# A change to a kernel

A Trainium2 kernel in Tile. Each change is traced through the code before it is run; then its result is given, and at the end why.

## The inputs

From the reference program:

~~~python
D_MODEL = 1024
BATCH = 1
SEQ = 1024
DEPTH = 1
DSA_PATTERNS = ((128, 1), (512, 4), (2048, 16))
DSA_GROUPS = 3
DSA_HEADS = 8
DSA_HEAD_DIM = 64
DSA_WIDTH = DSA_HEADS * DSA_HEAD_DIM
DSA_BLOCK = 128
ROPE_THETA = 10000.0
GDN_HEADS = 8
GDN_KEY_DIM = 64
GDN_VAL_DIM = 64
GDN_K_WIDTH = GDN_HEADS * GDN_KEY_DIM
GDN_V_WIDTH = GDN_HEADS * GDN_VAL_DIM
GDN_CONV = 4
GDN_CHUNK = 64
NORM_EPS = 1e-6
IN_SIZES = (
    DSA_GROUPS * 3 * DSA_WIDTH,
    DSA_WIDTH,
    2 * GDN_K_WIDTH + GDN_V_WIDTH,
    GDN_V_WIDTH,
    GDN_HEADS,
    GDN_HEADS,
    D_MODEL,
    D_MODEL,
)
IN_WIDTH = sum(IN_SIZES)
kernel_name = 'hybrid_dilated_attn_gated_deltanet_block'
_drawn_inputs = setup_inputs
def setup_inputs(seed: int = 0) -> dict:
    key = jax.random.key(seed)
    ks = jax.random.split(key, 12)
    f32 = jnp.float32
    x = jax.random.normal(ks[0], (BATCH, SEQ, D_MODEL), f32)
    norm_w = 1.0 + 0.05 * jax.random.normal(ks[1], (DEPTH, D_MODEL), f32)
    w_in = jax.random.normal(ks[2], (DEPTH, D_MODEL, IN_WIDTH), f32) * D_MODEL ** -0.5
    conv_w = jax.random.normal(ks[3], (DEPTH, GDN_CONV, 2 * GDN_K_WIDTH + GDN_V_WIDTH), f32) * GDN_CONV ** -0.5
    a_log = jnp.log(jax.random.uniform(ks[4], (DEPTH, GDN_HEADS), f32, 1.0, 16.0))
    dt_bias = 0.5 * jax.random.normal(ks[5], (DEPTH, GDN_HEADS), f32)
    gdn_norm_w = 1.0 + 0.05 * jax.random.normal(ks[6], (DEPTH, GDN_VAL_DIM), f32)
    w_up_a = jax.random.normal(ks[7], (DEPTH, DSA_WIDTH, D_MODEL), f32) * DSA_WIDTH ** -0.5
    w_up_b = jax.random.normal(ks[8], (DEPTH, GDN_V_WIDTH, D_MODEL), f32) * GDN_V_WIDTH ** -0.5
    w_out = jax.random.normal(ks[9], (DEPTH, D_MODEL, D_MODEL), f32) * D_MODEL ** -0.5
    final_norm_w = 1.0 + 0.05 * jax.random.normal(ks[10], (D_MODEL,), f32)
    return {'x': x, 'norm_w': norm_w, 'w_in': w_in, 'conv_w': conv_w, 'a_log': a_log,
            'dt_bias': dt_bias, 'gdn_norm_w': gdn_norm_w, 'w_up_a': w_up_a, 'w_up_b': w_up_b,
            'w_out': w_out, 'final_norm_w': final_norm_w}
def setup_inputs(seed=0):
    import zlib
    import numpy as np
    out = dict(_drawn_inputs(seed))
    spreads = {}
    factors = {'gdn_norm_w': 3.654}
    for name, (base, spread) in spreads.items():
        noise = np.random.default_rng([zlib.crc32(name.encode()), seed]).standard_normal(out[name].shape)
        drawn = base * np.exp(spread * noise) if base else spread * noise
        out[name] = jnp.asarray(drawn.astype(out[name].dtype))
    for name, factor in factors.items():
        out[name] = (out[name] * factor).astype(out[name].dtype)
    return out
~~~

## The kernel

This version passes the check below. Parts that the changes do not touch are left out, as marked.

~~~python
from contextlib import ExitStack
import numpy as np
import concourse.bass as bass
import concourse.tile as tile
from concourse import mybir
from concourse._compat import with_exitstack
F32 = mybir.dt.float32
F16 = mybir.dt.float16
BF16 = mybir.dt.bfloat16
AF = mybir.ActivationFunctionType
ALU = mybir.AluOpType
AX = mybir.AxisListType
PSUM = bass.MemoryType.PSUM
S = 1024
D = 1024
KT = 8
EPS = 1e-6
H_SCALE = 16.0
W_SCALE = 256.0
P_SCALE = 1.0 / (H_SCALE * W_SCALE)
NEG = -1.0e30
U_ATT = 0
U_GDN = 18
U_Z = 24
U_GATE = 28
N_UNITS = 36
RUNS = 32
SOLVE_LATER = 1500
FETCH = (8, 14)
ATT_LEAD = 6
ATT_PACE = (2, 2, 1)
ATT_PACE_LAST = (2, 1, 1)
V_LAG = 14
K_LAG = 4
Q_LAG = 10
PACE = (3, 2, 3)
OB_LAG = 12
MERGE_LAG = 1
T0 = 2
M_LAG = 12
def att_unit(g, hs, what):
    return U_ATT + (g * 2 + hs) * 3 + what
def gdn_unit(hb, what):
    return U_GDN + hb * 3 + what
@with_exitstack
def hybrid_block(ctx: ExitStack, tc: tile.TileContext, A, dbg=None):
    nc = tc.nc
    V, SC, PE, GP = nc.vector, nc.scalar, nc.tensor, nc.gpsimd
    def dump(name, ap):
        if dbg and name in dbg:
            nc.sync.dma_start(out=dbg[name], in_=ap)
    def STT(out, in0, scalar, in1, op0, op1, eng=None):
        (eng or V).scalar_tensor_tensor(out, in0, scalar, in1, op0=op0, op1=op1)
    def TT(out, in0, in1, op, eng=None):
        (eng or V).tensor_tensor(out, in0, in1, op)
    ctx.enter_context(tc.manual_schedule(engines={nc.tensor.engine}))
    base = ctx.enter_context(tc.tile_pool(name="base", bufs=1))
    ps = ctx.enter_context(tc.tile_pool(name="ps", bufs=1, space=PSUM))
    def bank(tag, bufs):
        return ps.tile([128, 512], F32, name=f"ps_{tag}", tag=tag, bufs=bufs)
    start = [ctx.enter_context(ExitStack()) for _ in range(2)]
    wst = ctx.enter_context(tc.tile_pool(name="wst", bufs=1))
    sp = start[0].enter_context(tc.tile_pool(name="start", bufs=1))
    spr = start[1].enter_context(tc.tile_pool(name="startr", bufs=1, side="right"))
    xt = sp.tile([128, 4, D], F32, name="xt")
    xs = {i: spr.tile([128, KT, 256], F32, name=f"xs{i}") for i in (2, 3)}
    nwr = spr.tile([128, D], F32, name="nwr")
    def load_xt(t, c):
        cs = slice(512 * c, 512 * c + 512)
        nc.sync.dma_start(out=xt[:, t, cs], in_=A["x"][t * 128:t * 128 + 128, cs])
    def load_x(i):
        for c in range(2):
            nc.sync.dma_start(out=xs[i][:, 4 * c:4 * c + 4], in_=A["xT"][i - 2, :, 4 * c:4 * c + 4])
# ... lines 74 to 76 left out
    cons = base.tile([128, A["cons"].shape[1]], F32, name="cons")
    nc.sync.dma_start(out=cons[:, :128 + KT], in_=A["cons"][:, :128 + KT])
    off = [0]
    def part(n):
        off[0] += n
        return cons[:, off[0] - n:off[0]]
# ... lines 83 to 94 left out
    hide_b = base.tile([128, 64], BF16, name="hide_b")
    ident_b = base.tile([128, 128], BF16, name="ident_b")
    cw = base.tile([128, 12, 4], F32, name="cw")
    epsc = base.tile([128, 1], F32, name="epsc")
    V.memset(epsc, EPS)
    onec = base.tile([128, 1], F32, name="onec")
    V.memset(onec, 1.0)
    h_hi = base.tile([128, KT, S], F16, name="h_hi", tag="h_hi")
    h_lo = base.tile([128, KT, S], F16, name="h_lo", tag="h_lo")
    nw16 = base.tile([128, KT], F32, name="nw16")
    V.tensor_scalar(nw16, normw, H_SCALE, None, op0=ALU.mult)
    first = base.tile([128, 1], F32, name="first")
    SC.activation(first, epsc, AF.Sqrt)
    def load_w(src, c, n=256, eng=None):
        st = wst.tile([128, 4, n], F32, name="wstage", tag="wstage", bufs=2)
        (eng or nc.gpsimd).dma_start(out=st, in_=src[:, 4 * c:4 * c + 4])
        return st
    def w_hi(st, hi, c):
        SC.activation(hi[:, 4 * c:4 * c + 4], st, AF.Copy, scale=W_SCALE)
    def w_lo(st, hi, lo, c):
        STT(lo[:, 4 * c:4 * c + 4], st, W_SCALE, hi[:, 4 * c:4 * c + 4], ALU.mult, ALU.subtract)
    def unit_tiles():
        return [wst.tile([128, KT, 256], F16, name=n, tag=n, bufs=2) for n in ("whi", "wlo")]
    def mm3_steps(out, w, mov, ks=range(KT), first=True, last=True):
        wh, wl = w
        mh, ml = mov
        ks = list(ks)
        for i, k in enumerate(ks):
            PE.matmul(out, lhsT=wh(k), rhs=mh(k), start=first and i == 0, stop=False, skip_group_check=True)
            PE.matmul(out, lhsT=wh(k), rhs=ml(k), start=False, stop=False, skip_group_check=True)
            PE.matmul(out, lhsT=wl(k), rhs=mh(k), start=False, stop=last and i == len(ks) - 1,
                      skip_group_check=True)
            yield
    def mm3(*a, **kw):
        for _ in mm3_steps(*a, **kw):
            pass
    def proj(w, ct, hf, out):
        hi, lo = w
        p = bank("mm", 3)
        cs, ts = slice(ct * 128, ct * 128 + 128), slice(hf * 512, hf * 512 + 512)
        n = 0
        for _ in mm3_steps(p, (lambda k: hi[:, k, cs], lambda k: lo[:, k, cs]),
                           (lambda k: h_hi[:, k, ts], lambda k: h_lo[:, k, ts])):
            n += 1
            if n == KT:
                out(p)
            yield
    class Feed:
        def __init__(self):
            self.units, self.done, self.cur, self.late, self.now = [], set(), None, [], 0
            self.w, self.fetched = {}, []
        def add(self, name, src, gen):
            self.units.append((name, src, gen))
        def later(self, n, fn):
            self.late.append((self.now + n, fn))
        def split(self, st, hi, lo, c):
            w_hi(st, hi, c)
            w_lo(st, hi, lo, c)
        def fetch(self, src, tiles, at):
            for c in range(2):
                with tc.high_priority():
                    st = load_w(src, c)
                if at:
                    self.later(at[c], lambda st=st, c=c: self.split(st, *tiles, c))
                else:
                    self.split(st, *tiles, c)
        def prefetch(self, i, at):
            if i < len(self.units) and i not in self.w:
                self.w[i] = unit_tiles()
                self.fetch(self.units[i][1], self.w[i], at)
# ... lines 165 to 184 left out
        def tick(self, n, limit=None):
            for _ in range(n):
                if limit in self.done or not self.step():
                    break
        def until(self, name):
            while name not in self.done:
                assert self.step()
        def run(self, main, limit=None):
            for n in main:
                self.tick(n, limit)
    feed = Feed()
    rr = base.tile([128, 8], F32, name="rr")
    diag = base.tile([128, 2, 128], F32, name="diag", tag="diag", bufs=1)
    def add_squares(i, acc, c):
        eng = GP
        for k in (4 * c, 4 * c + 2):
            dst = acc if k == 0 else sp.tile([128, 2, 256], F32, name="sq", tag="sq", bufs=2)
            SC.activation(dst, xs[i][:, k:k + 2], AF.Square)
            if k:
                TT(acc, acc, dst, ALU.add, eng)
        if c:
            TT(acc[:, 0], acc[:, 0], acc[:, 1], ALU.add, eng)
    def new_acc(i):
        return xt[:, i, 0:512].rearrange("p (a b) -> p a b", a=2)
    def rstd(i, acc):
        pr = bank("G", 2)
        for tt in range(2):
            PE.matmul(pr[:, tt:tt + 1], lhsT=acc[:, 0, tt * 128:tt * 128 + 128], rhs=ones[:, 0:1],
                      start=(tt == 0), stop=True, skip_group_check=True)
        r = rr[:, 2 * i:2 * i + 2]
        SC.activation(r, pr[:, 0:2], AF.Sqrt, bias=epsc, scale=1.0 / D)
        V.reciprocal(r, r)
        TT(diag, ident[:, None, :].to_broadcast([128, 2, 128]), r[:, :, None].to_broadcast([128, 2, 128]), ALU.mult)
    def spread(i):
        pb = bank("G", 2)
        PE.matmul(pb[:, :256], lhsT=ones, rhs=diag.rearrange("p a b -> p (a b)"), start=True, stop=True)
        return pb
    def scale_x(i, pb, c, eng=None):
        for k in range(4 * c, 4 * c + 4):
            x = xs[i][:, k]
            STT(x, x, nw16[:, k:k + 1], pb[:, :256], ALU.mult, ALU.mult, eng)
    def split_h(i, c, n=4):
        for k in range(4 * c, 4 * c + 4, n):
            x, hl = xs[i][:, k:k + n], [h[:, k:k + n, i * 256:i * 256 + 256] for h in (h_hi, h_lo)]
            SC.copy(hl[0], x)
            TT(hl[1], x, hl[0], ALU.subtract)
    def quarter(p, w, ct, i):
        cs, ts = slice(ct * 128, ct * 128 + 128), slice(i * 256, i * 256 + 256)
        mm3(p[:, i % 2 * 256:i % 2 * 256 + 256], (lambda k: w[0][:, k, cs], lambda k: w[1][:, k, cs]),
            (lambda k: h_hi[:, k, ts], lambda k: h_lo[:, k, ts]), first=(i % 2 == 0))
    def rstd_rows(t):
        for c in range(2):
            junk = sp.tile([128, 2, 256], F32, name="sq", tag="sq", bufs=2).rearrange("p a b -> p (a b)")
            SC.activation(junk, xt[:, t, 512 * c:512 * c + 512], AF.Square, accum_out=ss[:, 2 * t + c:2 * t + c + 1])
        s0, s1 = ss[:, 2 * t:2 * t + 1], ss[:, 2 * t + 1:2 * t + 2]
        SC.activation(s0, s0, AF.Identity, bias=epsc, scale=1.0 / D)
        SC.activation(s1, s1, AF.Sqrt, bias=s0, scale=1.0 / D)
        V.reciprocal(s1, s1)
    def scale_rows(t):
        for c in range(2):
            x, n = xt[:, t, 512 * c:512 * c + 512], nwr[:, 512 * c:512 * c + 512]
            STT(x, x, ss[:, 2 * t + 1:2 * t + 2], n, ALU.mult, ALU.mult)
    def turn_rows(t):
        pts = [bank("G", 2), bank("G", 2)]
        for k in range(KT):
            PE.transpose(pts[k // 4][:, k % 4 * 128:k % 4 * 128 + 128], xt[:, t, 128 * k:128 * k + 128], ident)
        return pts
    def split_rows(t, pts, cs=(0, 1)):
        for c in cs:
            p = pts[c].rearrange("p (k n) -> p k n", k=4)
            hi, lo = [h[:, 4 * c:4 * c + 4, t * 128:t * 128 + 128] for h in (h_hi, h_lo)]
            SC.activation(hi, p, AF.Copy, scale=H_SCALE)
            STT(lo, p, H_SCALE, hi, ALU.mult, ALU.subtract)
    def rows_product(ps_, w, t, c):
        ts = slice(t * 128, t * 128 + 128)
        for a, b in ((0, h_hi), (0, h_lo), (1, h_hi)):
            for ct in range(2):
                for k in range(4 * c, 4 * c + 4):
                    PE.matmul(ps_[ct][:, ts], lhsT=w[a][:, k, ct * 128:ct * 128 + 128], rhs=b[:, k, ts],
                              start=(a == 0 and b is h_hi and t == 0 and k == 0), stop=(a == 1 and k == KT - 1),
                              skip_group_check=True)
    src = [A["w"][att_unit(2, 0, i)] for i in range(2)]
# ... lines 267 to 278 left out
    ss = base.tile([128, 8], F32, name="ss0")
# ... lines 280 to 346 left out
    o4 = ctx.enter_context(tc.tile_pool(name="o4", bufs=1))
    oT = {}
    def new_oT(br, ct, pool):
        oT[br, ct] = pool.tile([128, S], F32, name=f"oT{br}{ct}", tag=f"oT{br}", bufs=5)
# ... lines 351 to 355 left out
    kp = kp_.enter_context(tc.tile_pool(name="keys", bufs=1, side="right"))
    kT = [kp.tile([128, 16, 64], F32, name=f"kT{c}") for c in range(4)]
    att = ctx.enter_context(ExitStack())
    ap = att.enter_context(tc.tile_pool(name="att", bufs=1, side="right"))
    ropex = ctx.enter_context(ExitStack())
    ropex.enter_context(tc.tile_pool(name="gap", bufs=1)).tile([128, 512], F32, name="gap")
    rp = ropex.enter_context(tc.tile_pool(name="rope", bufs=1))
    tabs = rp.tile([128, 2, S], F32, name="tabs")
    nc.sync.dma_start(out=tabs, in_=A["tabs"])
    amask = ap.tile([128, 384], F32, name="amask")
    nc.sync.dma_start(out=amask, in_=A["amask"])
    DIL = (1, 4, 8)
    def rope_evict(p, ct, offset=None):
        with tc.high_priority(offset=offset):
            x = rp.tile([128, 512], F32, name="rx", tag=f"rx{ct}", bufs=2)
            SC.copy(x, p)
        return x
    def rope_half(g, pt, hf, ab, offset=0):
        d = DIL[g]
        ts = slice(hf * 512, hf * 512 + 512)
        with tc.high_priority(offset=offset):
            cos, sin = tabs[:, 0, ts], tabs[:, 1, ts]
            for n, (u, v, op) in (("A", (0, 1, ALU.subtract)), ("B", (1, 0, ALU.add))):
                t1 = rp.tile([128, 512], F32, name="rt1", tag="rt1", bufs=1)
                t2 = rp.tile([128, 512], F32, name="rt2", tag="rt2", bufs=1)
                TT(t1, ab[u], cos, ALU.mult)
                TT(t2, ab[v], sin, ALU.mult)
                o = rp.tile([128, 512], F32, name="ro", tag="ro", bufs=2)
# ... lines 384 to 390 left out
    def rope_out(pt, pieces):
        with tc.high_priority():
            for name, dst in pieces:
                for hd in range(4):
                    for o in dst(hd):
                        nc.sync.dma_start(out=o, in_=pt[name][32 * hd:32 * hd + 32])
    def rope_tiles():
        return {n: rp.tile([128, S], F16, name=f"pc{n}", tag=f"pc{n}", bufs=1) for n in ("Ah", "Al", "Bh", "Bl")}
# ... lines 399 to 404 left out
                def out(p):
                    ab.append(rope_evict(p, len(ab)))
                    if len(ab) == 2:
                        rope_half(g, pt, hf, ab)
                        if hf == 1:
                            rope_out(pt, pieces)
# ... lines 411 to 413 left out
    def rope_first(g, ws, pieces):
        pts = [rope_tiles(), {}]
        for n in "AB":
            both = ap.tile([128, 2, S], F16, name=f"pk{n}", tag="Vh" if n == "A" else "Vl", bufs=2)
# ... lines 418 to 428 left out
    def qk_tiles():
        return (ap.tile([128, 4, S], F16, name="Qs", tag="Qs", bufs=2),
                ap.tile([128, 4, S], F16, name="Ks", tag="Ks", bufs=2),
                ap.tile([128, 2, S], F16, name="Kl", tag="Kl", bufs=2))
    def pieces_of(tiles, what):
        Q, K, Kl = tiles[:3]
        def qrow(base_even, base_odd):
            return lambda hd: [Q[b:b + 32, hd] for b in [base_even if hd % 2 == 0 else base_odd]]
        if what == 0:
            return [("Ah", qrow(0, 64)), ("Bh", qrow(32, 96)), ("Al", qrow(64, 0)), ("Bl", qrow(96, 32))]
        return [
            ("Ah", lambda hd: [K[0:32, hd], K[64:96, hd]]),
            ("Bh", lambda hd: [K[32:64, hd], K[96:128, hd]]),
            ("Al", lambda hd: [Kl[64 * (hd % 2):64 * (hd % 2) + 32, hd // 2]]),
            ("Bl", lambda hd: [Kl[64 * (hd % 2) + 32:64 * (hd % 2) + 64, hd // 2]]),
        ]
    def tok(g, h, k, j):
        if g == 0:
            return h[:, k, j * 128:j * 128 + 128]
        if g == 1:
            return h[:, k].rearrange("p (n r) -> p r n", r=4)[:, j // 2, 128 * (j % 2):128 * (j % 2) + 128]
        return h[:, k].rearrange("p (n r) -> p r n", r=8)[:, j]
    def v_unit(g, tiles):
        def gen(w):
            wh, wl = w
            Vh = ap.tile([128, 8, 256], F16, name="Vh", tag="Vh", bufs=2)
            Vl = ap.tile([128, 8, 256], F16, name="Vl", tag="Vl", bufs=2)
# ... lines 456 to 473 left out
    def att_run(g, hs, ts, pace):
# ... lines 475 to 477 left out
        def blocks(j):
            if g == 2:
                return [j]
            first = j == 0 if g == 0 else j % 2 == 0
            return [j] if first else [j - 1, j]
        def scores(s):
# ... lines 484 to 487 left out
            if par == 0:
                osbs[j] = ap.tile([128, 264], F32, name="osb", tag="osb", bufs=3)
# ... lines 490 to 501 left out
            P = ap.tile([128, 2, 256], F32, name="sm", tag="sm", bufs=2)
# ... lines 503 to 511 left out
        def turn(s):
            nk = len(blocks(steps[s][0]))
            P = Ps.pop(s)
# ... lines 515 to 520 left out
            th = ap.tile([128, 512], F16, name="th", tag="th", bufs=2)
            tl = ap.tile([128, 512], F16, name="tl", tag="tl", bufs=2)
# ... lines 523 to 569 left out
    def combine(hs, j, osb):
        rows = slice(j * 128, j * 128 + 128)
        og = ap.tile([128, 2, 264], F32, name="og", tag="og", bufs=2)
        for i, g in enumerate((1, 2)):
            nc.sync.dma_start(out=og[:, i], in_=dram[g, hs][rows])
        md = ap.tile([128, 3, 8], F32, name="md", tag="md", bufs=2)
        V.tensor_copy(md[:, 0], osb[:, 256:264])
        V.tensor_copy(md[:, 1:3], og[:, :, 256:264])
        sml = ap.tile([128, 3, 4], F32, name="sml", tag="sml", bufs=2)
        f = ap.tile([128, 3, 4], F32, name="f", tag="f", bufs=2)
        mx = ap.tile([128, 3, 4], F32, name="mx", tag="mx", bufs=2)
# ... lines 581 to 583 left out
        SC.activation(f, sml, AF.Exp, scale=-1.0)
# ... lines 585 to 589 left out
        def hv(x):
            return x.rearrange("p (h v) -> p h v", v=64)
        for i, src in ((1, og[:, 0, :256]), (2, og[:, 1, :256]), (0, osb[:, :256])):
            TT(hv(src), hv(src), f[:, i, :, None].to_broadcast([128, 4, 64]), ALU.mult)
        acc = ap.tile([128, 256], F32, name="acc", tag="acc", bufs=2)
        TT(acc, og[:, 0, :256], og[:, 1, :256], ALU.add)
        TT(acc, acc, osb[:, :256], ALU.add)
        def turn_out():
            pt = bank("G", 2)
            for c in range(2):
                PE.transpose(pt[:, c * 128:c * 128 + 128], acc[:, c * 128:c * 128 + 128], ident)
            for c in range(2):
                SC.copy(oT["a", 2 * hs + c][:, rows], pt[:, c * 128:c * 128 + 128])
        return turn_out
    wba = wst.tile([128, 4, 256], F32, name="wba", tag="wstage", bufs=2)[:, 0, :128].rearrange("p (k c) -> p k c", c=16)
    nc.gpsimd.dma_start(out=wba, in_=A["w_ba"])
    wbas = base.tile([128, KT, 32], F16, name="wbas", tag="diag", bufs=1)
# ... lines 607 to 611 left out
    def gate_unit(i, out):
        br, u = ("a", i) if i < 4 else ("b", i - 4)
        def gen(w):
            for c in range(2):
                for hf in range(2):
                    def take(p):
                        with tc.high_priority():
                            out(br, 2 * u + c, hf, p)
                    yield from proj(w, c, hf, take)
        feed.add(("gate", i), A["w"][U_GATE + i], gen)
    def gate_spill(br, dt, hf, p):
        if hf == 0:
            gsp[br, dt] = tc.dram_tile([128, S], F32, name=f"gsp{br}{dt}")
        t = gpool[0].tile([128, 512], F32, name="gst", tag=gpool[1], bufs=2)
        SC.activation(t, p, AF.Tanh, scale=0.5 * P_SCALE)
        nc.sync.dma_start(out=gsp[br, dt][:, hf * 512:hf * 512 + 512], in_=t)
    def gate_keep(pool, tag, bufs):
        def f(br, dt, hf, p):
            if hf == 0:
                sig[br, dt] = pool().tile([128, S], F32, name=f"sg{br}{dt}", tag=tag, bufs=bufs)
            SC.activation(sig[br, dt][:, hf * 512:hf * 512 + 512], p, AF.Tanh, scale=0.5 * P_SCALE)
        return f
    sets = [(g, hs) for g in (2, 1, 0) for hs in range(2)]
    tiles = {}
    def tiles_of(s):
        def get():
            if s not in tiles:
                tiles[s] = list(qk_tiles())
            return tiles[s]
        return get
    for s in sets:
        src = [A["w"][att_unit(*s, i)] for i in range(3)]
# ... lines 644 to 663 left out
    pp_ = pctx.enter_context(tc.tile_pool(name="gpre", bufs=1))
    gpool[:] = pp_, "gst"
    def conv_unit(hb, what, dst_of, then=None):
        def gen(w):
            for c in range(2):
# ... lines 669 to 671 left out
                for hf in range(2):
                    def take(p):
                        with tc.high_priority():
                            xc = pp_.tile([128, 515], F32, name="xc", tag="xc", bufs=2)
                            if hf == 0:
                                V.memset(xc[:, 0:3], 0.0)
                            else:
                                V.tensor_copy(xc[:, 0:3], last[0][:, 512:515])
                            SC.copy(xc[:, 3:515], p)
                            a = pp_.tile([128, 512], F32, name="ca", tag="ca", bufs=2)
                            SC.activation(a, p, AF.Copy, scale=cw[:, cidx, 3:4])
                            for j in (2, 1, 0):
                                STT(a, xc[:, j:j + 512], cw[:, cidx, j:j + 1], a, ALU.mult, ALU.add)
                            th = pp_.tile([128, 512], F32, name="cth", tag="cth", bufs=1)
# ... lines 686 to 688 left out
                        last.append(xc)
                        if hf == 1 and then:
                            then(c, dst)
                    yield from proj(w, c, hf, take)
# ... lines 693 to 695 left out
    for hb in range(2):
        conv_unit(hb, 1, lambda c, hb=hb: kT[2 * hb + c])
    ba = pp_.tile([128, 8, 16], F32, name="ba")
    pba = bank("mm", 3)
    for t in range(8):
        tk = slice(t * 128, t * 128 + 128)
        for k in range(KT):
            PE.matmul(pba[:, t * 32:t * 32 + 32], lhsT=h_hi[:, k, tk], rhs=wbas[:, k], start=(t == 0 and k == 0),
                      stop=False, skip_group_check=True)
            PE.matmul(pba[:, t * 32:t * 32 + 16], lhsT=h_lo[:, k, tk], rhs=wbas[:, k, 0:16], start=False,
                      stop=(k == KT - 1), skip_group_check=True)
        feed.tick(1)
    pv = pba[:, :256].rearrange("p (t c) -> p t c", c=32)
    SC.activation(ba, pv[:, :, 16:32], AF.Copy, scale=P_SCALE)
    STT(ba, pv[:, :, 0:16], P_SCALE, ba, ALU.mult, ALU.add)
    beta = kp.tile([128, 8, 8], F32, name="beta")
    gg = kp.tile([128, 8, 8], F32, name="gg")
    tmpa = pp_.tile([128, 8, 8], F32, name="tmpa")
# ... lines 714 to 718 left out
    SC.activation(tmpa, tmpa, AF.Exp, scale=-1.0)
    SC.activation(tmpa, tmpa, AF.Ln, bias=onec)
    STT(gg, gg, 0.0, tmpa, ALU.max, ALU.add)
    ea = pp_.tile([128, 8], F32, name="ea")
    SC.activation(ea, alog, AF.Exp)
    STT(gg, gg, -1.0, ea[:, None, :].to_broadcast([128, 8, 8]), ALU.mult, ALU.mult)
    eG = kp.tile([128, 8, 8], F32, name="eG")
    eGl = kp.tile([128, 8, 8], F32, name="eGl")
    dec = kp.tile([128, 8, 2, 4], F32, name="dec")
    feed.tick(5)
    pg = bank("G", 2)
    ggf = gg.rearrange("p t h -> p (t h)")
    PE.matmul(pg[:, 0:64], lhsT=upto, rhs=ggf, start=True, stop=True, skip_group_check=True)
    PE.matmul(pg[:, 64:128], lhsT=later, rhs=ggf, start=False, stop=True, skip_group_check=True)
    gx = pp_.tile([128, 8, 2, 8], F32, name="gx")
    for c2 in range(2):
        V.tensor_scalar(gx[:, :, c2], gg, half_ind[:, c2:c2 + 1], None, op0=ALU.mult)
    ones64 = pp_.tile([128, 64], F32, name="ones64")
    V.memset(ones64, 1.0)
    for h2 in range(2):
        PE.matmul(pg[64 * h2:64 * h2 + 64, 128:192], lhsT=ones64,
                  rhs=gx.rearrange("p t c (q e) -> p (t c) q e", e=2)[:, :, :, h2],
                  start=False, stop=True, skip_group_check=True)
    SC.activation(eG.rearrange("p t h -> p (t h)"), pg[:, 0:64], AF.Exp)
    SC.activation(eGl.rearrange("p t h -> p (t h)"), pg[:, 64:128], AF.Exp)
    SC.activation(dec.rearrange("p t c q -> p (t c q)"), pg[:, 128:192], AF.Exp)
    for n, t_ in (("beta", beta), ("gg", gg), ("eG", eG), ("eGl", eGl), ("dec", dec)):
        dump(n, t_)
    feed.tick(ATT_LEAD)
# ... lines 748 to 752 left out
    gp = gctx.enter_context(tc.tile_pool(name="gdn", bufs=1, side="right"))
    p2_ = pctx.enter_context(tc.tile_pool(name="gpre2", bufs=1))
    def bc(x, n):
        return x[..., None].to_broadcast(list(x.shape) + [n])
    qT = [gp.tile([128, 16, 64], F32, name=f"qT{c}") for c in range(4)]
    E = [gp.tile([128, 8, 2, 2, 64], F32, name=f"E{hb}") for hb in range(2)]
    MT = [gp.tile([128, 8, 2, 2, 64], F32, name=f"MT{hb}") for hb in range(2)]
    Sb = gp.tile([128, 4, 128], F32, name="Sb")
    GP.memset(Sb, 0.0)
    Rv = gp.tile([128, 8, 8, 64], F32, name="Rv")
    kss = gp.tile([128, 8, 4], F32, name="kss")
    rk = gp.tile([128, 8, 8], F32, name="rk")
    rq = gp.tile([128, 8, 8], F32, name="rq")
    brk = gp.tile([128, 8, 8], F32, name="brk")
    bgk = gp.tile([128, 8, 8], F32, name="bgk")
    def rnorm(dst, ssum, post):
        SC.activation(ssum, ssum, AF.Sqrt, bias=epsc)
        V.reciprocal(dst, ssum)
        if post != 1.0:
            V.tensor_scalar(dst, dst, post, None, op0=ALU.mult)
    def heads_h2(x):
        return x.rearrange("p t (q e) -> p t e q", e=2)
    def decay(hb):
        gh = heads_h2(gg[:, :, 4 * hb:4 * hb + 4])
        for t in range(8):
            gm = p2_.tile([128, 2, 2, 64], F32, name="gm", tag="gm", bufs=2)
            TT(gm, bc(gh[:, t], 64), upto64[:, None, None, :].to_broadcast([128, 2, 2, 64]), ALU.mult)
            p = bank("G", 2)
            PE.matmul(p[:, :256], lhsT=later, rhs=gm.rearrange("p a b c -> p (a b c)"), start=True, stop=False)
            PE.matmul(p[:, :256], lhsT=ident_b, rhs=hide_b[:, None, :].to_broadcast([128, 4, 64]),
                      start=False, stop=True)
            SC.activation(E[hb][:, t].rearrange("p a b c -> p (a b c)"), p[:, :256], AF.Exp)
            feed.tick(2)
    def sumsq(hb, src, dst):
        for t0 in range(0, 8, 2):
            p = bank("S", 2)
            for t in (0, 1):
                for c in range(2):
                    o = (2 * t + c) * 128
                    PE.transpose(p[:, o:o + 128],
                                 src[2 * hb + c][:, 2 * (t0 + t):2 * (t0 + t) + 2].rearrange("p c i -> p (c i)"), ident)
            SC.activation(p, p, AF.Square)
            V.tensor_reduce(dst[:, t0:t0 + 2], p.rearrange("p (t h c) -> p t h c", t=2, c=64), AX.X, ALU.add)
            feed.tick(2)
    def pairs(hb, src, dst):
        for t0 in (0, 4):
            for h2 in range(2):
                p = bank("G", 2)
                rows = slice(64 * h2, 64 * h2 + 64)
                for tt in range(4):
                    for c in range(2):
                        for c2 in range(2):
                            ch = 2 * (t0 + tt) + c2
                            o = (tt * 2 + c) * 64
                            PE.matmul(p[64 * c2:64 * c2 + 64, o:o + 64], lhsT=kT[2 * hb + c][rows, ch],
                                      rhs=src[2 * hb + c][rows, ch], start=(tt == 0 and c == 0), stop=True,
                                      skip_group_check=True)
                fl = lambda x: x[:, t0:t0 + 4, h2].rearrange("p t q i -> p t (q i)")
                TT(fl(dst), p.rearrange("p (t m) -> p t m", t=4), fl(E[hb]), ALU.mult)
                feed.tick(2)
    def keys_side(hb):
        hsl = slice(4 * hb, 4 * hb + 4)
        sumsq(hb, kT, kss)
        rnorm(rk[:, :, hsl], kss, 1.0)
        TT(brk[:, :, hsl], rk[:, :, hsl], beta[:, :, hsl], ALU.mult)
        TT(bgk[:, :, hsl], brk[:, :, hsl], eG[:, :, hsl], ALU.mult)
        pack = p2_.tile([128, 2, 8, 4], F32, name="pack", tag="pack", bufs=1)
        for i, x in enumerate((brk, rk)):
            V.tensor_copy(pack[:, i].rearrange("p t (e q) -> p t e q", e=2), heads_h2(x[:, :, hsl]))
        pairs(hb, kT, MT[hb])
        m_d = tc.dram_tile([4, 32, 32, 32], F32, name=f"m_d{hb}")
        for kb in range(4):
# ... lines 825 to 830 left out
        packT = p2_.tile([64, 128], F32, name="packT", tag="packT", bufs=1)
        SC.copy(packT, pp[0:64, 0:128])
        sc_d = tc.dram_tile([2, 4, 32, 32], F32, name=f"sc_d{hb}")
        for i in range(2):
            nc.sync.dma_start(out=sc_d[i].rearrange("k n i -> n k i"),
                              in_=packT[32 * i:32 * i + 32].rearrange("p (k i) -> p k i", i=32))
        bsc = p2_.tile([128, 2, 32], F32, name="bsc", tag="bsc", bufs=2)
        nc.sync.dma_start(out=bsc, in_=sc_d.rearrange("a k n i -> (k n) a i"))
        return m_d, bsc
    def solve(hb, m_d, bsc):
        As = p2_.tile([128, 32, 32], F32, name="As", tag="As", bufs=1)
# ... lines 842 to 844 left out
        X = p2_.tile([128, 32, 32], F32, name="X", tag="X", bufs=1)
        GP.memset(X, 0.0)
        GP.memset(X.rearrange("p a b -> p (a b)")[:, ::33], 1.0)
        for k in range(31):
            n = 31 - k
            tmp = p2_.tile([128, 256], F32, name="stmp", tag="stmp", bufs=1)
            tv = tmp[:, :(k + 1) * n].rearrange("p (a b) -> p a b", b=n)
            TT(tv, As[:, k:k + 1, k + 1:].to_broadcast([128, k + 1, n]),
               X[:, :k + 1, k:k + 1].to_broadcast([128, k + 1, n]), ALU.mult)
            TT(X[:, :k + 1, k + 1:], X[:, :k + 1, k + 1:], tv, ALU.subtract)
        T1 = p2_.tile([128, 32, 32], F32, name="T1", tag="As", bufs=1)
        STT(T1, X.rearrange("p j i -> p i j"), -1.0, bsc[:, 1, :, None].to_broadcast([128, 32, 32]),
# ... lines 857 to 862 left out
    def merge(hb, u_d, t_d):
        U = MT[hb]
        T1p = p2_.tile([128, 8, 4, 32], F32, name="T1p", tag="T1p", bufs=1)
# ... lines 866 to 872 left out
        def left(t):
            py = bank("S", 2)
            for h in range(4):
                for c2 in range(2):
                    r = 64 * c2
                    PE.matmul(py[r + 32:r + 64, h * 32:h * 32 + 32],
                              lhsT=U[r:r + 32, t, h // 2, h % 2, 32:64], rhs=T1p[r:r + 32, t, h],
                              start=(h == 0), stop=True, skip_group_check=True)
            Y = p2_.tile([128, 4, 32], F32, name="Y", tag="Y", bufs=MERGE_LAG + 1)
            bh = brk[:, t, 4 * hb:4 * hb + 4].rearrange("p (q e) -> p e q", e=2)
            for c2 in range(2):
                r = slice(64 * c2 + 32, 64 * c2 + 64)
                with tc.high_priority():
                  TT(Y[r].rearrange("p (e q) i -> p e q i", e=2),
                   py[r, :128].rearrange("p (e q i) -> p e q i", e=2, q=2), bc(bh[r], 32), ALU.mult)
            return Y
        def right(t, Y):
            pu = bank("O", 1)
            for h in range(4):
                for c2 in range(2):
                    r = 64 * c2
                    PE.matmul(pu[r:r + 32, h * 32:h * 32 + 32], lhsT=Y[r + 32:r + 64, h],
                              rhs=U[r + 32:r + 64, t, h // 2, h % 2, 32:64],
                              start=(h == 0), stop=True, skip_group_check=True)
            for c2 in range(2):
                r = slice(64 * c2, 64 * c2 + 32)
                with tc.high_priority():
                  SC.copy(U[r, t, :, :, 32:64], pu[r, :128].rearrange("p (e q i) -> p e q i", e=2, q=2))
        Ys = {}
        for t in range(8 + MERGE_LAG):
            if t < 8:
# ... lines 904 to 908 left out
    def values(hb):
        def then(c, vT):
            h0 = 4 * hb + 2 * c
            def turn(t0):
                p = bank("O", 1)
                for tt in range(4):
                    PE.transpose(p[:, tt * 128:tt * 128 + 128],
                                 vT[:, 2 * (t0 + tt):2 * (t0 + tt) + 2].rearrange("p c i -> p (c i)"), ident)
                TT(Rv[:, t0:t0 + 4, h0:h0 + 2], p.rearrange("p (t h v) -> p t h v", t=4, v=64),
                   bc(beta[:, t0:t0 + 4, h0:h0 + 2], 64), ALU.mult)
            feed.later(V_LAG, lambda: turn(0))
            feed.later(V_LAG + 3, lambda: turn(4))
        conv_unit(hb, 2, lambda c: p2_.tile([128, 16, 64], F32, name="vT", tag="vT", bufs=2), then)
# ... lines 922 to 924 left out
    for hb in range(2):
        conv_unit(hb, 0, lambda c, hb=hb: qT[2 * hb + c])
    gate_unit(5, gate_spill)
    side, solved = [], []
    for hb in range(2):
        decay(hb)
    for hb in range(2):
        feed.until(("gdn", hb, 1))
        feed.tick(K_LAG)
        side.append(keys_side(hb))
        with tc.high_priority(offset=-SOLVE_LATER):
            solved.append(solve(hb, *side[hb]))
    feed.until(("gdn", 1, 2))
    feed.tick(M_LAG)
    merge(0, *solved[0])
    for hb in range(2):
        feed.until(("gdn", hb, 0))
        if hb:
            merge(1, *solved[1])
        else:
            feed.tick(Q_LAG)
        pairs(hb, qT, E[hb])
        sumsq(hb, qT, rq[:, :, 4 * hb:4 * hb + 4])
    feed.until(("gate", 5))
    assert not feed.late
    at, U = E, MT
    pctx.close()
    cctx = ctx.enter_context(ExitStack())
    cp = cctx.enter_context(tc.tile_pool(name="chain", bufs=1, side="right"))
    fp = ctx.enter_context(tc.tile_pool(name="fin", bufs=1))
    fpb = ctx.enter_context(tc.tile_pool(name="finb", bufs=1))
    osp = {}
    zs = {}
    def z_unit(br, u, take):
        def gen(w):
            for c in range(2):
                for hf in range(2):
                    def out(p):
                        take(br, 2 * u + c, hf, p)
                    yield from proj(w, c, hf, out)
        feed.add(("z", br, u), A["w"][U_Z + 2 * (br == "b") + u], gen)
    def z_silu(out, p):
        with tc.high_priority():
            th = fp.tile([128, 512], F32, name="zt", tag="zt", bufs=1)
            SC.activation(th, p, AF.Tanh, scale=0.5 * P_SCALE)
            STT(out, th, 1.0, p, ALU.add, ALU.mult)
    def z_now(br, ct, hf, p):
        ts = slice(hf * 512, hf * 512 + 512)
        gate = fp.tile([128, 512], F32, name="zs", tag="zs", bufs=2)
        z_silu(gate, p)
        STT(gate, gate, 0.5 * P_SCALE * H_SCALE, oT[br, ct][:, ts], ALU.mult, ALU.mult)
        if hf == 0:
            osp[br, ct] = o4.tile([128, 2, S], F16, name=f"os{br}{ct}", tag=f"oT{br}", bufs=5)
        n = osp[br, ct]
        SC.copy(n[:, 0, ts], gate)
        TT(n[:, 1, ts], gate, n[:, 0, ts], ALU.subtract)
    def z_keep(br, ct, hf, p):
        if hf == 0:
            zs[ct] = fpb.tile([128, S], F32, name=f"zb{ct}", tag="oTb", bufs=5)
        z_silu(zs[ct][:, hf * 512:hf * 512 + 512], p)
# ... lines 985 to 990 left out
    oss = gp.tile([128, 8, 8], F32, name="oss")
    ob = Rv
    def pv(x):
        return x.rearrange("p (h v) -> p h v", v=64)
    for t in range(8):
# ... lines 996 to 998 left out
        for c in range(4):
            PE.transpose(pkt[:, c * 128:c * 128 + 128],
                         kT[c][:, 2 * t:2 * t + 2].rearrange("p c i -> p (c i)"), ident)
        kdec = cp.tile([128, 8, 64], F32, name="kdec", tag="kdec", bufs=1)
        with tc.high_priority():
            TT(kdec, pv(pkt), bc(eGl[:, t], 64), ALU.mult)
        oq = cp.tile([128, 8, 64], F32, name="oq", tag="oq", bufs=1)
        vn = cp.tile([128, 8, 64], F32, name="vn", tag="vn", bufs=2)
        for c2 in range(2):
            ch = 2 * t + c2
            r = slice(64 * c2, 64 * c2 + 64)
            z = Rv[:, 0] if ch == 0 else cp.tile([128, 8, 64], F32, name="z", tag="z", bufs=1)
            if ch:
              pk = bank("S", 2)
              for c in range(4):
                PE.matmul(pk[r, c * 128:c * 128 + 128], lhsT=kT[c][:, ch], rhs=Sb[:, c],
                          start=(c == 0), stop=True, skip_group_check=True)
              pq = bank("S", 2)
              for c in range(4):
                PE.matmul(pq[r, c * 128:c * 128 + 128], lhsT=qT[c][:, ch], rhs=Sb[:, c],
                          start=(c == 0), stop=True, skip_group_check=True)
              with tc.high_priority():
                TT(z[r], pv(pk[r]), bc(bgk[r, t], 64), ALU.mult)
                TT(z[r], Rv[r, t], z[r], ALU.subtract)
              TT(oq[r], pv(pq[r]), bc(eG[r, t], 64), ALU.mult)
              TT(Sb, Sb, bc(dec[:, t, c2], 128), ALU.mult)
            else:
                GP.memset(oq[r], 0.0)
            feed.tick(PACE[0])
            pvn = bank("O", 1)
            for h in range(8):
                PE.matmul(pvn[r, h * 64:h * 64 + 64], lhsT=U[h // 4][r, t, h % 2, (h % 4) // 2], rhs=z[r, h],
                          start=(h == 0), stop=True, skip_group_check=True)
            with tc.high_priority():
                TT(vn[r], pv(pvn[r]), bc(rk[r, t], 64), ALU.mult)
            feed.tick(PACE[1])
            pS = bank("S", 2)
            for c in range(4):
                PE.matmul(pS[:, c * 128:c * 128 + 128], lhsT=kdec[r, 2 * c:2 * c + 2].rearrange("p h v -> p (h v)"),
                          rhs=vn[r, 2 * c:2 * c + 2], start=(c == 0), stop=True, skip_group_check=True)
            with tc.high_priority():
                for h2 in range(2):
                    rr = slice(64 * h2, 64 * h2 + 64)
                    TT(Sb[rr, :, rr], Sb[rr, :, rr], pS[rr].rearrange("p (c v) -> p c v", v=128)[:, :, rr], ALU.add)
            feed.tick(PACE[2])
        po = bank("G", 2)
        for c2 in range(2):
            r = slice(64 * c2, 64 * c2 + 64)
            for h in range(8):
                PE.matmul(po[r, h * 64:h * 64 + 64], lhsT=at[h // 4][r, t, h % 2, (h % 4) // 2], rhs=vn[r, h],
                          start=(h == 0), stop=True, skip_group_check=True)
        TT(ob[:, t], oq, pv(po), ALU.add)
        sq = cp.tile([128, 8, 64], F32, name="gsq2", tag="gsq2", bufs=1)
        SC.activation(sq, ob[:, t], AF.Square)
        V.tensor_reduce(oss[:, t], sq, AX.X, ALU.add)
    fac = gp.tile([128, 8, 8], F32, name="fac")
    TT(fac, rq, rq, ALU.mult)
    STT(fac, fac, 1.0 / 64.0, oss, ALU.mult, ALU.mult)
    SC.activation(fac, fac, AF.Sqrt, bias=epsc)
    V.reciprocal(fac, fac)
    TT(fac, fac, rq, ALU.mult)
    for t in range(8):
        TT(ob[:, t], ob[:, t], bc(fac[:, t], 64), ALU.mult)
    feed.tick(OB_LAG)
    for hf in range(2):
        for ct in range(4):
            ts = slice(hf * 512, hf * 512 + 512)
            p = bank("G", 2)
            for t in range(4):
# ... lines 1068 to 1070 left out
            n = osp["b", ct] if ("b", ct) in osp else fpb.tile([128, 2, S], F16, name=f"osb{ct}", tag="oTb", bufs=5)
            osp["b", ct] = n
            sc = 0.5 * P_SCALE * H_SCALE
            SC.activation(n[:, 0, ts], zs[ct][:, ts], AF.Copy, scale=sc)
            STT(n[:, 1, ts], zs[ct][:, ts], sc, n[:, 0, ts], ALU.mult, ALU.subtract)
            feed.tick(2)
    feed.until(("gate", 6))
# ... lines 1078 to 1080 left out
    fp2 = ctx.enter_context(tc.tile_pool(name="fin2", bufs=1))
    NR = 10
    gate_unit(7, gate_keep(lambda: fp2, "sgk", 2))
    for br, dt in sorted(gsp, key=lambda x: x[::-1]):
        sig[br, dt] = fp2.tile([128, S], F32, name=f"sg{br}{dt}", tag="sg2", bufs=NR)
        nc.sync.dma_start(out=sig[br, dt], in_=gsp[br, dt])
    m_hi = base.tile([128, KT, S], F16, name="m_hi", tag="h_hi")
    m_lo = base.tile([128, KT, S], F16, name="m_lo", tag="h_lo")
    wo_hi = fp2.tile([128, KT, D], F16, name="wo_hi")
    wo_lo = fp2.tile([128, KT, D], F16, name="wo_lo")
    def up_unit(u):
        def gen(w):
            wh, wl = w
            for c in range(2):
                dt = 2 * u + c
                cs = slice(c * 128, c * 128 + 128)
                if u < 2:
                    uu = 2 * u + c
                    us = slice(uu * 256, uu * 256 + 256)
                    feed.fetch(A["w_out"][uu], [wo_hi[:, :, us], wo_lo[:, :, us]], (10, 13))
                for hf in range(2):
                    ts = slice(hf * 512, hf * 512 + 512)
                    for bi, br in enumerate("ab"):
                        p = bank("S", 2) if bi == 0 else bank("mm", 3)
                        for i, _ in enumerate(mm3_steps(
                                p, (lambda k: wh[:, k, cs], lambda k: wl[:, k, cs]),
                                (lambda k: osp[br, k - 4 * bi][:, 0, ts], lambda k: osp[br, k - 4 * bi][:, 1, ts]),
                                ks=range(4 * bi, 4 * bi + 4))):
                            if i == 3:
                                STT(sig[br, dt][:, ts], sig[br, dt][:, ts], 1.0, p, ALU.add, ALU.mult)
                            if i == 3 and bi:
                                m = sig["a", dt][:, ts]
                                TT(m, m, sig["b", dt][:, ts], ALU.add)
                                sc = 0.5 * P_SCALE * H_SCALE
                                SC.activation(m_hi[:, dt, ts], m, AF.Copy, scale=sc)
                                STT(m_lo[:, dt, ts], m, sc, m_hi[:, dt, ts], ALU.mult, ALU.subtract)
                            yield
        feed.add(("up", u), A["w_up"][u], gen)
# ... lines 1119 to 1121 left out
    fw = fp2.tile([128, D], F32, name="fw")
    nc.sync.dma_start(out=fw, in_=A["fnw"])
    for t in range(8):
        tk = slice(t * 128, t * 128 + 128)
        xr = fp2.tile([128, D], F32, name="xr", tag="sg2", bufs=NR)
        nc.sync.dma_start(out=xr, in_=A["x"][tk])
        ss = fp2.tile([128, 4], F32, name="ss", tag="ss", bufs=2)
        junk = fp2.tile([128, 512], F32, name="junk", tag="sg2", bufs=NR)
# ... lines 1130 to 1141 left out
def _constants():
    f = np.float32
    p = np.arange(128)
    same = (p[:, None] // 64) == (p[None, :] // 64)
# ... lines 1146 to 1158 left out
    tabs = np.stack([np.tile(np.cos(ang).T, (4, 1)), np.tile(np.sin(ang).T, (4, 1))], axis=1) * sc
# ... lines 1160 to 1184 left out
def _layout(x, norm_w, w_in, conv_w, a_log, dt_bias, gdn_norm_w, w_up_a, w_up_b, w_out, final_norm_w):
# ... lines 1186 to 1189 left out
    cons = np.concatenate([
# ... lines 1191 to 1196 left out
        np.tile(np.asarray(gdn_norm_w)[0], 2).reshape(128, 1),
# ... lines 1198 to 1215 left out
def kernel(**inputs):
    import concourse.bacc as _bacc
    from concourse.bass_utils import run_bass_kernel_spmd as _run
    arrays = _layout(**inputs)
    nc = _bacc.Bacc("TRN2", target_bir_lowering=False, num_devices=1)
    aps = {n: nc.dram_tensor(f"in_{n}", a.shape, mybir.dt.from_np(a.dtype), kind="ExternalInput").ap()
           for n, a in arrays.items()}
    aps["out"] = nc.dram_tensor("out_0", (S, D), F32, kind="ExternalOutput").ap()
    with tile.TileContext(nc) as tc:
        hybrid_block(tc, aps)
    r = _run(nc, [{f"in_{n}": a for n, a in arrays.items()}], core_ids=[0])
    return r.results[0]["out_0"].reshape(1, S, D)
~~~

## The check

Each version is built for the chip and then run in the instruction-level simulator with its race detector on. The run must end, and the outputs must be finite and agree with the reference within bounds. A version can fail by a data race, a semaphore race, a deadlock, NaN or inf, wrong values, a read of memory that it has not written, or a refusal by the build. The simulator fills memory that was never written with NaN and refuses most reads of bytes that still belong to an earlier tile. Tile gives a tile its slot at its first write; tiles of one tag take their slots in the order in which the code first writes them, while other ready work may be reordered; a deadlock over slots is found when the kernel is built.

## Change 1, to the kernel above

~~~diff
--- before.py
+++ after.py
@@ -757,7 +757,7 @@
     qT = [gp.tile([128, 16, 64], F32, name=f"qT{c}") for c in range(4)]
     E = [gp.tile([128, 8, 2, 2, 64], F32, name=f"E{hb}") for hb in range(2)]
     MT = [gp.tile([128, 8, 2, 2, 64], F32, name=f"MT{hb}") for hb in range(2)]
-    Sb = gp.tile([128, 4, 128], F32, name="Sb")
+    Sb = gp.tile([128, 4, 64], F32, name="Sb")
     GP.memset(Sb, 0.0)
     Rv = gp.tile([128, 8, 8, 64], F32, name="Rv")
     kss = gp.tile([128, 8, 4], F32, name="kss")
@@ -883,7 +883,7 @@
             for c2 in range(2):
                 r = slice(64 * c2 + 32, 64 * c2 + 64)
                 with tc.high_priority():
-                  TT(Y[r].rearrange("p (e q) i -> p e q i", e=2),
+                    TT(Y[r].rearrange("p (e q) i -> p e q i", e=2),
                    py[r, :128].rearrange("p (e q i) -> p e q i", e=2, q=2), bc(bh[r], 32), ALU.mult)
             return Y
         def right(t, Y):
@@ -897,7 +897,7 @@
             for c2 in range(2):
                 r = slice(64 * c2, 64 * c2 + 32)
                 with tc.high_priority():
-                  SC.copy(U[r, t, :, :, 32:64], pu[r, :128].rearrange("p (e q i) -> p e q i", e=2, q=2))
+                    SC.copy(U[r, t, :, :, 32:64], pu[r, :128].rearrange("p (e q i) -> p e q i", e=2, q=2))
         Ys = {}
         for t in range(8 + MERGE_LAG):
             if t < 8:
@@ -1007,21 +1007,24 @@
         for c2 in range(2):
             ch = 2 * t + c2
             r = slice(64 * c2, 64 * c2 + 64)
-            z = Rv[:, 0] if ch == 0 else cp.tile([128, 8, 64], F32, name="z", tag="z", bufs=1)
+            z = Rv[:, 0]
             if ch:
-              pk = bank("S", 2)
-              for c in range(4):
-                PE.matmul(pk[r, c * 128:c * 128 + 128], lhsT=kT[c][:, ch], rhs=Sb[:, c],
-                          start=(c == 0), stop=True, skip_group_check=True)
-              pq = bank("S", 2)
-              for c in range(4):
-                PE.matmul(pq[r, c * 128:c * 128 + 128], lhsT=qT[c][:, ch], rhs=Sb[:, c],
-                          start=(c == 0), stop=True, skip_group_check=True)
-              with tc.high_priority():
-                TT(z[r], pv(pk[r]), bc(bgk[r, t], 64), ALU.mult)
-                TT(z[r], Rv[r, t], z[r], ALU.subtract)
-              TT(oq[r], pv(pq[r]), bc(eG[r, t], 64), ALU.mult)
-              TT(Sb, Sb, bc(dec[:, t, c2], 128), ALU.mult)
+                z = cp.tile([128, 8, 64], F32, name="z", tag="z", bufs=1)
+                pkq = [bank("S", 2), bank("S", 2)]
+                for i, src in enumerate((kT, qT)):
+                    for h2, p in enumerate(pkq):
+                        e = slice(64 * h2, 64 * h2 + 64)
+                        for c in range(4):
+                            o = (4 * i + c) * 64
+                            PE.matmul(p[r, o:o + 64], lhsT=src[c][e, ch], rhs=Sb[e, c], start=(i == 0 and c == 0),
+                                      stop=True, skip_group_check=True)
+                with tc.high_priority():
+                    for h2, p in enumerate(pkq):
+                        TT(z[r, h2::2], pv(p[r])[:, :4], bc(bgk[r, t, h2::2], 64), ALU.mult)
+                    TT(z[r], Rv[r, t], z[r], ALU.subtract)
+                for h2, p in enumerate(pkq):
+                    TT(oq[r, h2::2], pv(p[r])[:, 4:], bc(eG[r, t, h2::2], 64), ALU.mult)
+                TT(Sb, Sb, bc(dec[:, t, c2], 64), ALU.mult)
             else:
                 GP.memset(oq[r], 0.0)
             feed.tick(PACE[0])
@@ -1032,14 +1035,13 @@
             with tc.high_priority():
                 TT(vn[r], pv(pvn[r]), bc(rk[r, t], 64), ALU.mult)
             feed.tick(PACE[1])
-            pS = bank("S", 2)
-            for c in range(4):
-                PE.matmul(pS[:, c * 128:c * 128 + 128], lhsT=kdec[r, 2 * c:2 * c + 2].rearrange("p h v -> p (h v)"),
-                          rhs=vn[r, 2 * c:2 * c + 2], start=(c == 0), stop=True, skip_group_check=True)
+            pS = bank("G", 2)
+            for h in range(8):
+                e = slice(64 * (h % 2), 64 * (h % 2) + 64)
+                PE.matmul(pS[e, h // 2 * 64:h // 2 * 64 + 64], lhsT=kdec[r, h], rhs=vn[r, h],
+                          start=(h < 2), stop=True, skip_group_check=True)
             with tc.high_priority():
-                for h2 in range(2):
-                    rr = slice(64 * h2, 64 * h2 + 64)
-                    TT(Sb[rr, :, rr], Sb[rr, :, rr], pS[rr].rearrange("p (c v) -> p c v", v=128)[:, :, rr], ALU.add)
+                TT(Sb, Sb, pS[:, :256].rearrange("p (c v) -> p c v", v=64), ALU.add)
             feed.tick(PACE[2])
         po = bank("G", 2)
         for c2 in range(2):
~~~

### Trace

1. The hunks in order.
- `Sb` goes from `[128, 4, 128]` to `[128, 4, 64]` in pool `gp`.
- Two hunks in `merge` only re-indent a statement under `with tc.high_priority():`.
- In the chunk loop `pk` and `pq` (tag S) become `pkq`, two S banks indexed by head parity `h2`. The products use 64 partitions each, and the `z`, `oq` and `Sb` scaling follow the new shapes.
- `pS` moves from tag S to tag G. Eight 64x64 products replace four 128x128 ones, and one add into `Sb` replaces two diagonal adds.

2. The `merge` hunks. `TT(Y[r]...` stays the only statement of its `with`, and its continuation line sits inside the open parenthesis. `SC.copy(U[r, t, ...` is likewise alone. The meaning is unchanged.

3. Does the smaller `Sb` hold the same state? Before, `Sb[:, c]` was block diagonal: the adds touched only `Sb[rr, :, rr]` with `rr` at 0-63 or 64-127, and the rest stayed at the memset's zero. Now partition 64*h2+d, block c, column v holds head 2c+h2. `GP.memset(Sb, 0.0)` covers all 256 columns of the new tile, so the first add reads zeros. The tile shrinks by 1 KiB per partition, so space is not at risk.

4. The `pkq` products, first trip with `ch` = 1 (t=0, c2=1, r=64-127).
- i=0: for h2=0, `p` is bank S0, e=0-63, and c=0..3 write columns 0, 64, 128, 192. For h2=1, bank S1, e=64-127, same columns.
- i=1 with qT: columns 256, 320, 384, 448 in both banks.
- Operands: `src[c][e, ch]` is [64,64], `Sb[e, c]` is [64,64], both start at partition 64*h2, and the output starts at 64*c2. Row and column positions are 0 or 64, which are legal tile positions.

5. Does `start=(i == 0 and c == 0)` clear anything still needed? In each bank it fires once, on the first matmul there, and clears quadrants 2-3 of that bank for r=64-127. The other seven write disjoint columns whose bits are clear, so they overwrite. The h2=1 start is in another bank. Nothing accumulates, so each block is one clean product. For ch=2 (r=0-63) the same holds for quadrants 0-1, and for ch=15 (t=7, c2=1) it matches ch=1.

6. Do two row tiles meet in one bank? The Trainium skill's PSUM page says different row tiles must not write one bank at once, and the Tile-level tracking does not cover that for two TensorE writes. Here row tile 0 writes only `pkq[0]` and row tile 64 only `pkq[1]`, two live tiles of one tag with `bufs=2`, hence two banks. The indexing by `h2` closes the question.

7. Head order on the reads. `pv(p[r])` is [64,8,64]; `[:, :4]` is the kT half by c, and `[:, 4:]` the qT half. They go to `z[r, h2::2]` and `oq[r, h2::2]`, heads h2, h2+2, h2+4, h2+6, which is 2c+h2. The old column c*128+h2*64 was head 2c+h2 too. `bgk[r, t, h2::2]` and `eG[r, t, h2::2]` have shape [64,4], and `bc` gives [64,4,64]; shapes agree. For h2=1 the slice takes 1,3,5,7, inside 8. Each TT has one PSUM input, and its output and inputs start at 64*c2. The two parities fill all of `z[r]` before `Rv[r, t] - z[r]`, and all of `oq[r]`.

8. `TT(Sb, Sb, bc(dec[:, t, c2], 64))`: `dec` is [128,8,2,4], so the broadcast is [128,4,64]. `dec` was formed at `pg[64 * h2:...]` with q as the pair, so partition half is h2 and the last index is c. It reads `Sb` after the eight-per-parity matmuls by tracked write-after-read.

9. The `pS` products for c2=0, r=0-63. h=0: e=0-63, columns 0-63, start. h=1: e=64-127, columns 0-63, start. h=2: e=0-63, columns 64-127, no start. h=7: e=64-127, columns 192-255. Does h=1's start destroy h=0? The zero region is bank times quadrants written: h=0 covers quadrants 0-1 and h=1 covers 2-3, so no. Columns 64-255 are clear in both halves and are overwritten. All eight share one row tile (r), with column tiles 0 and 64, which the PSUM page allows in one bank with disjoint partitions.

10. The add: `pS[:, :256]` viewed as [128,4,64] has partition half h%2 and block h//2, matching `Sb`'s layout. All 128x256 elements read were written by the eight matmuls. The old off-diagonal products of `kdec` and `vn` were never added, so nothing is lost.

11. Can the slots deadlock? The tensor engine keeps written order. Tag S in the loop now has just `pkq` from printed lines: two slots, both freed by the `z` and `oq` TTs. The `oq` TT at the next t waits for `oq` (bufs=1) to be released by `TT(ob[:, t], oq, pv(po), ALU.add)`, whose `po` matmuls come earlier on the tensor queue. Tag G: `pS` for c2=0, `pS` for c2=1, `po`, possibly also `pkt`, whose allocation is left out. With `pkt` in G, the c2=1 `pS` needs `pkt` freed by the `kdec` TT, `po` needs the c2=0 `pS` freed by its `Sb` add, the next `pkt` needs the c2=1 add, and the next c2=0 `pS` needs `po`'s `ob` add or the next `pkt` freed by its `kdec` TT. Every releasing read depends only on earlier tensor instructions. With `pkt` in S the same applies.

12. Does interleaved feed work take G or S between? `feed.tick` there runs `proj`, which uses `bank("mm", 3)`, and its z and gate callbacks take no printed bank of either tag. `assert not feed.late` shows no pending `turn` calls at the phase boundary. The line that queues the units inside the loop is left out.

13. Names. `src`, `e`, `o`, `i` and `p` are rebound at function level. `sumsq`, `pairs` and `fetch` take `src` as a parameter; `up_unit` fetches from `A` directly. A closure over the outer `src` in left-out lines would belong to attention units already consumed. `rr` is no longer clobbered, and no later printed line uses it. `z` for ch=0 is still `Rv[:, 0]`.

14. Weighing. No fault survived. The riskiest new access is the paired row-tile writes into S banks, closed by `for h2, p in enumerate(pkq)` giving each row tile its own bank; next is the two-start `pS` group, closed by `start=(h < 2)` on disjoint quadrants. The left-out lines naming `Sb` or `pkt`'s tag are the residual doubt. The forecast is that the version passes.

Verdict before the run: it passes the check (chance of passing: 89 in 100).

### Result

The version passed the check.

## Why change 1 passed

A near version failed with a data race:

~~~text
PsumBankConflict: PSUM bank conflict (core 0): PE WRITE(ps_S_10429) and the earlier PE WRITE(ps_S_10429) both use PSUM bank 4, partitions 64-95, and nothing orders them: the earlier instruction is PE instruction #11465 and engine PE is only synchronized with PE instructions through #11446. PSUM collision: two Tensor Engine matmuls from different row tiles (stationary operands at SBUF partitions 0 and 64, tiling mode 64x64) write the same PSUM bank quadrant (partitions 64-127 and 64-127) without ordering. The PE array runs different row tiles of one tiling mode concurrently; on trn2 this is NRT error 1004 (PSUM_COLLISION) at 4 or more fp32 columns per matmul and silently wrong sums at 1-2 col [cut]
~~~

From that version to this one:

~~~diff
--- before.py
+++ after.py
@@ -1011,14 +1011,18 @@
             if ch:
                 z = cp.tile([128, 8, 64], F32, name="z", tag="z", bufs=1)
-                pk, pq = [bank("S", 2), bank("S", 2)]
-                for p, src in ((pk, kT), (pq, qT)):
-                    for h in range(8):
-                        e = slice(64 * (h % 2), 64 * (h % 2) + 64)
-                        PE.matmul(p[r, h * 64:h * 64 + 64], lhsT=src[h // 2][e, ch], rhs=Sb[e, h // 2],
-                                  start=(h == 0), stop=True, skip_group_check=True)
+                pkq = [bank("S", 2), bank("S", 2)]
+                for i, src in enumerate((kT, qT)):
+                    for h2, p in enumerate(pkq):
+                        e = slice(64 * h2, 64 * h2 + 64)
+                        for c in range(4):
+                            o = (4 * i + c) * 64
+                            PE.matmul(p[r, o:o + 64], lhsT=src[c][e, ch], rhs=Sb[e, c], start=(i == 0 and c == 0),
+                                      stop=True, skip_group_check=True)
                 with tc.high_priority():
-                    TT(z[r], pv(pk[r]), bc(bgk[r, t], 64), ALU.mult)
+                    for h2, p in enumerate(pkq):
+                        TT(z[r, h2::2], pv(p[r])[:, :4], bc(bgk[r, t, h2::2], 64), ALU.mult)
                     TT(z[r], Rv[r, t], z[r], ALU.subtract)
-                TT(oq[r], pv(pq[r]), bc(eG[r, t], 64), ALU.mult)
+                for h2, p in enumerate(pkq):
+                    TT(oq[r, h2::2], pv(p[r])[:, 4:], bc(eG[r, t, h2::2], 64), ALU.mult)
                 TT(Sb, Sb, bc(dec[:, t, c2], 64), ALU.mult)
             else:
@@ -1032,5 +1036,5 @@
                 TT(vn[r], pv(pvn[r]), bc(rk[r, t], 64), ALU.mult)
             feed.tick(PACE[1])
-            pS = bank("S", 2)
+            pS = bank("G", 2)
             for h in range(8):
                 e = slice(64 * (h % 2), 64 * (h % 2) + 64)
~~~

The place most likely to break is the pair of products that read `Sb` by halves. With `Sb` packed to `[128, 4, 64]`, head parity picks the stationary operand's start partition, 0 or 64, so the two parities are different row tiles. Both write output partitions `r`.

The deciding rule is in the Trainium skill's PSUM page and in the message: two TensorE writes from different row tiles of one tiling mode into one bank and quadrant must not run unordered.

The near version looped `for h in range(8)` with `e = slice(64 * (h % 2), 64 * (h % 2) + 64)` into one `p`, so neighbouring matmuls alternated row tiles 0 and 64 in one S bank. The message reports that: two PE writes to one `ps_S` tile, stationary operands at partitions 0 and 64, mode 64x64, partitions 64-127, which is `r` for `c2` = 1. The first such pair is likely at `ch` = 1; the message does not name the lines.

Here `for h2, p in enumerate(pkq)` ties the bank to the parity, so each S bank receives one row tile only. The reads follow with `z[r, h2::2]`, `[:, :4]` and `[:, 4:]`.

`pS` keeps alternating `e`, but there `e` picks output partitions; both operands start at `r`, one row tile per trip.

On a chip. No chip run of this version is shown, and a pass in the simulator leaves that open.

The trace in hindsight. The forecast was right. Step 6 decided it: it asked whether two row tiles meet in one bank and closed that with the indexing by `h2`. Steps 5 and 9 closed the start flags and the one-row-tile `pS`. In step 11 the claim about tag S holds, since the printed `up_unit`, which also draws `bank("S", 2)`, is defined only after the chunk loop, and the claim that the c2=1 `pS` needs `pkt` freed is made only for `pkt` in G. That step and step 12 rested on left-out lines for `pkt`'s tag and the queued units. The pass settles that the slots do not deadlock.

To carry over. When a matmul's contraction is split to 64 partitions so that operands start at 0 and 64, check that different row tiles of one tiling mode do not write one PSUM bank and quadrant unordered, and, where each row tile gets its own bank, that the readers pick columns by the same split.
